# A change to a kernel

A Trainium2 kernel in raw Bass. Each change is traced through the code before it is run; then its result is given, and at the end why.

## The inputs

From the reference program:

~~~python
D_MODEL = 1024
BATCH = 1
SEQ = 512
DEPTH = 1
DEC_BATCH = 8
DEC_SEQ = 4
PAST_LEN = 2048
PAGE_SIZE = 128
HEAD_DIM = 64
N_MLSTM_HEADS = 8
N_NSA_HEADS = 8
N_KV_HEADS = 2
GQ = N_NSA_HEADS // N_KV_HEADS
MLSTM_W = N_MLSTM_HEADS * HEAD_DIM
NSA_W = N_NSA_HEADS * HEAD_DIM
MIX_WIDTH = MLSTM_W + NSA_W
KV_W = N_KV_HEADS * HEAD_DIM
MLSTM_CHUNK = 64
MLSTM_CONV = 4
CMP_BLOCK = 32
SEL_BLOCK = 64
SEL_TOPK = 16
WINDOW = 512
NSA_QBLOCK = 64
N_BUCKETS = 32
MAX_DISTANCE = 128
D_FF = 2688
FFN_CONV = 3
ALPHA = (2.0 * DEPTH) ** 0.25
BETA = (8.0 * DEPTH) ** -0.25
LN_EPS = 1e-5
IN_SIZES = (2 * MLSTM_W, MLSTM_W, MLSTM_W, N_MLSTM_HEADS, N_MLSTM_HEADS,
            NSA_W, KV_W, KV_W, KV_W, KV_W, KV_W, KV_W, 3 * N_NSA_HEADS)
IN_WIDTH = sum(IN_SIZES)
kernel_name = "hymba_mlstm_nsa_convffn_decode_step"
~~~

The reference program's inputs, by name, type and shape:

~~~text
x_prompt: float32 [1, 512, 1024]
x_sample: float32 [8, 4, 1024]
cache_nsa_kv: float32 [160, 128, 4, 2, 64]
cache_win_kv: float32 [8, 512, 2, 2, 64]
state_mlstm_c: float32 [8, 8, 64, 64]
state_mlstm_n: float32 [8, 8, 64]
state_mlstm_m: float32 [8, 8]
state_mlstm_conv: float32 [8, 3, 1024]
state_ffn_conv: float32 [8, 2, 5376]
page_table: int32 [8, 16]
w_in: float32 [1024, 3368]
b_in: float32 [3368]
mlstm_conv_w: float32 [4, 1024]
mlstm_conv_b: float32 [1024]
mlstm_norm_w: float32 [512]
nsa_pool_w: float32 [2, 32, 2]
rel_bias: float32 [32, 8]
w_out: float32 [1024, 1024]
ln1_w: float32 [1024]
ln1_b: float32 [1024]
w_up: float32 [1024, 5376]
b_up: float32 [5376]
ffn_conv_w: float32 [3, 5376]
ffn_conv_b: float32 [5376]
w_down: float32 [2688, 1024]
b_down: float32 [1024]
ln2_w: float32 [1024]
ln2_b: float32 [1024]
~~~

## The kernel

This version passes the check below. Parts that the changes do not touch are left out, as marked.

~~~python
import math
from contextlib import ExitStack
import numpy as np
import concourse.bass as bass
from concourse import mybir
F32 = mybir.dt.float32
F32R = mybir.dt.float32r
I32 = mybir.dt.int32
ALU = mybir.AluOpType
ACT = mybir.ActivationFunctionType
AX = mybir.AxisListType.X
D = 1024
KD = D // 128
T = 512
QT = T // 128
NB, TS = 8, 4
SG, GROUPS = 4, 2
ROWS = 32
NS = NB * TS
NT = T + NS
HALF = T // 2
H, HD = 8, 64
NG, GQ = 2, 4
ZT = 27
UP = 42
FT = UP // 2
# ... lines 27 to 31 left out
QUADS = PAGES // 4
SETS = 1 + QUADS
V_RING = 4
# ... lines 35 to 41 stand in the diff
WIN = 512
ALPHA = 2.0 ** 0.25
# ... lines 44 to 48 left out
Z_G, Z_NQ = 0, 1
Z_SK, Z_WK, Z_SV, Z_WV, Z_CK, Z_CV = 5, 6, 7, 8, 9, 10
Z_MQ, Z_MK, Z_MO, Z_MV = 11, 15, 19, 23
G_I, G_F, G_N = 0, 32, 64
def table(*widths):
    at, n = {}, 0
    for name, w in widths:
        at[name] = (n, w)
        n += w
# ... lines 58 to 64 stand in the diff
                  ("rowsel", 256))
NREL = 640
# ... lines 67 to 161 left out
def layer(nc, a):
    with ExitStack() as ctx:
        def sb(name, shape, dt=F32):
            return ctx.enter_context(nc.sbuf_tensor(name, shape, dt))
        def sem(name):
# ... lines 167 to 173 stand in the diff
                ("mixt", [128, KD, NT]),
                ("arena", [128, 11296]))]
        with ExitStack() as scope:
# ... lines 177 to 182 stand in the diff
        smem = sb("smem", [128, 2 * SCW])
        gfx = sb("gfx", [64, NT])
        gf = gfx[0:8, :]
        dsc = sb("dsc", [128, 1256])
# ... lines 187 to 195 left out
        s4 = sb("s4", [128, 32])
        var = sb("var", [128, 32])
        epsc = sb("epsc", [128, 1])
        sm = sb("sm", [128, 72])
        wpad = sb("wpad", [128, NG * (4 + 80 + 2 * CW)])
# ... lines 201 to 206 stand in the diff
            n, w = C128[name]
            return cst[:, n:n + w]
# ... lines 209 to 211 left out
        def vec(name, i, p0=0, p1=128):
            n = COL[name][0] + i
            return col[p0:p1, n:n + 1]
# ... lines 215 to 217 left out
        ident, causal, avg, ones = k128("ident"), k128("causal"), k128("avg"), k128("ones")
# ... lines 219 to 225 left out
        hm = dsc[:, 0:192].rearrange("p (n c) -> p n c", n=8)
        mc = dsc[:, 192:408].rearrange("p (n c) -> p n c", n=8)
# ... lines 228 to 234 stand in the diff
        rows = mixt[0:40, 0:4, :].rearrange("p k c -> p (k c)")[:, 0:2048].rearrange("p (s c) -> p s c", s=2)
# ... lines 236 to 239 left out
        def by_block(ap):
            return ap.rearrange("p (n c) -> p n c", c=128)
# ... lines 242 to 263 left out
        kcp = work[:, 3840:3856]
        mxs = work[:, 3856:3872].rearrange("p (n g) -> p n g", g=NG)
        den = work[:, 3872:3896]
        cmx = work[:, 3896:3904]
# ... lines 268 to 282 stand in the diff
        pages = arena[:, 8224:11296].rearrange("p (s c) -> p s c", s=PAGE_RING)
        vkey = arena[:, 8224:11296].rearrange("p (k s c) -> p k s c", k=6, s=SG)
        score = smem[:, :].rearrange("p (g c) -> p g c", g=GROUPS)
        pts = [k128("onehot")[:, 0:512], k128("maskw")]
# ... lines 287 to 299 left out
        st = sm[:, 40:56]
        gr = sm[:, 56:64]
        def wide(t, n=KD):
# ... lines 303 to 320 stand in the diff
        conv_done, silu_done = sem("conv_done"), sem("silu_done")
# ... lines 322 to 324 left out
        rel_sb, rel_out, tb_in = sem("rel_sb"), sem("rel_out"), sem("tb_in")
# ... lines 326 to 339 left out
        np_pv = sem("np_pv")
# ... lines 341 to 360 stand in the diff
        pg_used, nd_z, nd_qb, nd_pp, nd_pe = (sem(n) for n in ("pg_used", "nd_z", "nd_qb", "nd_pp", "nd_pe"))
# ... lines 362 to 375 left out
        def by_sequence(buf, n, width):
            at = buf.shape[2] - NB * width
            return buf[:, n % buf.shape[1], at:at + NB * width].rearrange("p (b t) -> p b t", b=NB)
        def bc(ap, n):
            return ap.unsqueeze(len(ap.shape)).broadcast_to(list(ap.shape) + [n])
# ... lines 381 to 383 left out
        I_OUT, I_UP, I_DOWN = ZT, ZT + KD, ZT + KD + UP
        def high(eng, out, src):
            return eng.activation(out, src, ACT.Copy)
        def low(eng, out, src, hi):
            return eng.tensor_tensor(out, src, hi.bitcast(F32), ALU.subtract)
# ... lines 389 to 452 left out
        def stream(eng, kind, part, issued, g, i, h):
            if h == 0 and g < GROUPS:
                done = ring_item(g, i, 1 if i < 0 else 3) + 1
# ... lines 456 to 475 left out
        def _(sp):
            def load_weights(i):
# ... lines 478 to 480 left out
                sp.dma_start(wring[:, i % RING, 0:width], w[n]).then_inc(w_land[i % RING], 16)
            for k in range(KD // 2):
                sp.dma_start(xt[:, 2 * k:2 * k + 2, :], a["xt"][:, 2 * k:2 * k + 2, :]).then_inc(xin[k], 16)
# ... lines 484 to 491 left out
            sp.wait_ge(consts, NCONST)
            for n in range(ZT):
# ... lines 494 to 497 left out
                if n == Z_CV + 2:
                    sp.wait_ge(z_dve, Z_CV)
                    sp.dma_start(a["out_zkv"], zt[:, Z_SK:Z_SK + 6, :]).then_inc(stored, 16)
                if n == Z_MO + 1:
                    sp.wait_ge(conv_done, 8)
# ... lines 503 to 508 stand in the diff
            sp.dma_start(ctv, a["ct"]).then_inc(sd_in, 16)
            sp.dma_start(ntv, a["nt"]).then_inc(sd_in, 16)
            sp.wait_ge(w_used, ZT)
            sp.dma_start(n0, a["n0"]).then_inc(sd_in, 16)
            for i in range(I_OUT, I_OUT + RING):
                load_weights(i)
            sp.wait_ge(ml_ce, QT)
            sp.dma_start(a["out_c_p"], carried[:, QT % 2]).then_inc(st_cp, 16)
            sp.wait_ge(sd_dve, 4)
            sp.dma_start(a["out_m_s"], s32[:, 24:32]).then_inc(stored, 16)
            sp.wait_ge(sd_cn, 4)
            sp.dma_start(a["out_c_s"], ctv).then_inc(st_cs, 16)
            sp.wait_ge(sd_end, 1)
            sp.dma_start(a["out_n_s"], n0).then_inc(st_n, 16)
            sp.wait_ge(sd_end, 2)
            sp.wait_ge(st_cs, 16)
            sp.wait_ge(stored, 64)
            sp.dma_start(a["out_win_s"], a["win"][:, TS:, :]).then_inc(stored, 16)
            sp.dma_start(hf, a["hf"]).then_inc(hist, 16)
            sp.wait_ge(np_mx, QT)
            for k in range(KD):
# ... lines 530 to 539 stand in the diff
                sp.wait_ge(s, 16)
        @block.gpsimd
        def _(pool):
# ... lines 543 to 590 left out
            for t in range(4):
                c3 = ctv[:, t, :].rearrange("p (b e) -> p b e", b=NB)
                pool.tensor_tensor(c3, c3, bc(scb[:, 8 * t:8 * t + 8], HD), ALU.mult).then_inc(sd_cm, 1)
            pool.wait_ge(st_cp, 16)
            pool.memset(scp, 0.0).then_inc(np_z, 1)
# ... lines 596 to 617 stand in the diff
                step(act, "act", ins)
            def constant(dst, name):
                act.dma_start(dst if name in ("ohp", "hm", "m0") else dst[tuple(slice(None) for _ in dst.shape)],
# ... lines 621 to 626 left out
            for k in range(KD):
                act.wait_ge(xin[k // 2], 16)
                high(act, arena_hi[:, k, :], xt[:, k, :]).then_inc(x_hi, 1)
# ... lines 630 to 633 left out
            def silu(n):
# ... lines 635 to 637 left out
                act.activation(zt[:, Z_MQ + n, T:NT].rearrange("p (b t) -> p b t", b=NB),
                               by_sequence(tq, n, 7)[:, :, 0:TS], ACT.Silu).then_inc(silu_done, 1)
            def conv_rows(m):
# ... lines 641 to 646 left out
                us = u[:, 515:571].rearrange("p (b t) -> p b t", b=NB)
# ... lines 648 to 652 left out
            def sigmoid_rows(n):
                if n == Z_G:
                    dst, src, b = gsig[:, :], q4[n % 2][G_N:G_N + 24], vec("b_in", n, G_N, G_N + 24)
                else:
                    dst, src, b = zt[:, n, :], q4[n % 2], vec("b_in", n)
# ... lines 658 to 683 left out
            def cmp_keys_t(p):
                t = bundle("cmp_keys", p)
                for g in range(NG):
                    q = slice(64 * g, 64 * g + 64)
                    for s in range(SG):
                        last = act.activation(kct[q, s].rearrange("p (u k c) -> p u k c", u=QUADS, k=4),
# ... lines 690 to 746 left out
            for n in range(ZT):
# ... lines 748 to 762 left out
                if n == Z_G:
                    act.wait_ge(g_pre, 1)
                    link(act.activation(lnb[:, :], gf, ACT.Abs))
                    link(act.activation(lnb[:, :], lnb[:, :], ACT.Exp, scale=-1.0))
# ... lines 767 to 774 stand in the diff
                for _, half in steps[2:]:
                    decode_half(*half)
            for i in range(QT + 1):
                n = 128 if i < QT else NS
                act.wait_ge(tok_t, 3 * i + 2)
                act.activation(tk[0:n, i, :], bank[5][0:n, :], ACT.Copy, scale=QS).then_inc(tok_k_ev, 1)
                act.wait_ge(tok_t, 3 * i + 3)
                act.activation(tkv[0:n, i, :, :].rearrange("p k c -> p (k c)"), bank[7][0:n, :],
                               ACT.Copy).then_inc(tok_k_ev, 1)
# ... lines 784 to 787 left out
            act.activation(var[:, :], var[:, :], ACT.Sqrt, bias=epsc[:, :], scale=1.0 / HD).then_inc(ml_sd, 1)
# ... lines 789 to 793 left out
            act.activation(at_sb, bank[4][0:32, 0:256], ACT.Copy).then_inc(sd_at, 1)
# ... lines 795 to 814 left out
            def probs_t(m):
# ... lines 816 to 818 left out
                for g in range(NG):
                    act.wait_ge(np_t, NG * m + g + 1)
                    act.activation(ptb[:, m % 2, g, 0:w], bank[4 + g][:, 0:w], ACT.Copy).then_inc(np_te, 1)
# ... lines 822 to 839 left out
            act.wait_ge(np_mx, QT)
# ... lines 841 to 847 stand in the diff
                act.wait_ge(ln_d, shifted_rows(base // KD, m))
                if m >= 2:
                    act.wait_ge(ln_a, (KD - 1) * (base // KD) + m - 1)
# ... lines 851 to 888 stand in the diff
                act.wait_ge(f_conv, 2 * i + 1)
                t = tf[:, 2 * i % 4, 0:560]
                act.activation(t, t, ACT.Gelu_apprx_tanh).then_inc(f_gelu, 1)
            def gated_hi(i):
                act.wait_ge(f_done, i + 1)
# ... lines 894 to 919 stand in the diff
                        gated_hi(n // 2 - 1)
            gated_hi(FT - 1)
            for m in range(KD):
                if m == 1:
                    shifted(1)
                    squared(KD, 0)
                for c in range(DOWN_PARTS):
                    i = I_DOWN + DOWN_PARTS * m + c
                    if i + 2 < len(ITEMS):
# ... lines 929 to 940 stand in the diff
                step(dve, "dve", ins)
            split_lo(dve, 0)
            for k in range(KD):
                dve.wait_ge(x_hi, k + 1)
                low(dve, xt_lo[:, k, :], xt[:, k, :], arena_hi[:, k, :]).then_inc(x_lo, 1)
# ... lines 946 to 969 left out
            def gates_in():
                dve.wait_ge(w_used, Z_G + 1)
                dve.wait_ge(gl_set, 2)
                for dst, p in ((gi, G_I), (gf, G_F)):
                    src, b = q4[Z_G % 2][p:p + 8], vec("b_in", Z_G, p, p + 8)
                    dve.tensor_scalar(dst[:, 0:T].rearrange("p (c t) -> p c t", c=2), src[:, :, 0:HALF], b, None, ALU.add)
                    last = dve.tensor_scalar(dst[:, T:NT], src[:, 1, HALF:HALF + NS], b, None, ALU.add)
# ... lines 977 to 1016 left out
            def sample_queries():
                dve.wait_ge(nd_z, 1)
                dve.wait_ge(z_dve, 4)
                for g in range(NG):
                    p = slice(64 * g, 64 * g + 64)
                    last = dve.tensor_copy(qb[p, :, 16 * g:16 * g + 16].rearrange("p b (j q) -> p b j q", j=GQ),
# ... lines 1023 to 1102 left out
            def to_mix(p):
                dve.wait_ge(nd_o, 2 * p + 2)
                for h in range(NG):
                    q = slice(64 * h, 64 * h + 64)
                    last = dve.tensor_copy(mixd[q, p].rearrange("p j (s q) -> p s j q", s=SG),
# ... lines 1108 to 1330 left out
            for t in range(4):
                last = dve.scalar_tensor_tensor(out=mixt[:, t, T:NT], in0=bank[4][:, 32 * t:32 * t + 32],
# ... lines 1333 to 1404 left out
            for k in range(KD):
                dve.wait_ge(m_hi, k + 1)
                low(dve, mixt_lo[:, k, :], mixt[:, k, :], arena_hi[:, k, :]).then_inc(m_lo, 1)
            def residual(base, m):
                t = xt[:, m, :]
                if base == 0:
                    if m == 0:
                        dve.wait_ge(xin2, 16 * KD)
# ... lines 1413 to 1420 stand in the diff
                dve.wait_ge(w_used, I_OUT + m + 1 if base == 0 else I_DOWN + DOWN_PARTS * (m + 1))
                t = xt[:, m, :]
                t2, p = t[:, 0:T].rearrange("p (c t) -> p c t", c=2), q4[m % 2]
                if base == 0 and m == 0:
                    dve.scalar_tensor_tensor(out=t2, in0=t2, scalar=ALPHA, in1=p[:, :, 0:HALF], op0=ALU.mult, op1=ALU.add)
                    dve.scalar_tensor_tensor(out=t[:, T:NT], in0=t[:, T:NT], scalar=ALPHA, in1=p[:, 1, HALF:HALF + NS],
                                             op0=ALU.mult, op1=ALU.add).then_inc(ln_d, 1)
                else:
# ... lines 1429 to 1470 stand in the diff
                residual(0, m)
                added(0, m)
# ... lines 1473 to 1480 stand in the diff
            def gate(i):
                dve.wait_ge(f_gelu, i + 1)
                dve.wait_ge(f_conv, 2 * i + 2)
                t1, t2 = tf[:, 2 * i % 4, :], tf[:, (2 * i + 1) % 4, :]
                s1, s2 = (by_sequence(tf, n, 6)[:, :, 0:TS] for n in (2 * i, 2 * i + 1))
                dve.tensor_tensor(zt[:, i, 0:T], t1[:, 0:T], t2[:, 0:T], ALU.mult)
# ... lines 1487 to 1526 stand in the diff
                    gate(n // 2 - 1)
                    if n >= 4:
                        gated_lo(n // 2 - 2)
# ... lines 1530 to 1538 stand in the diff
                    if i + 2 < len(ITEMS):
                        split_lo(dve, i + 2)
                added(KD, m)
# ... lines 1542 to 1556 stand in the diff
                for c in range(parts):
                    i = first + c
                    pe.wait_ge(w_lo, i + 1)
                    for k in range(kt):
                        kk = c * kt + k
                        if split is not None:
                            pe.wait_ge(split, kk + 1)
                        wh = whi[:, i % 2, 128 * k:128 * k + 128]
                        wl = wring_r[:, i % RING, 128 * k:128 * k + 128]
                        end = kk == parts * kt - 1
                        for n, (w, x) in enumerate(((wh, hi(kk)), (wh, lo(kk)), (wl, hi(kk)))):
                            pe.matmul(out[:, 0, 0:HALF], w, x[:, 0:HALF], start=(kk == 0 and n == 0),
                                      stop=(end and n == 2))
                            mm = pe.matmul(out[:, 1, 0:width - HALF], w, x[:, HALF:width],
                                           start=(kk == 0 and n == 0), stop=(end and n == 2))
                        if k == kt - 1:
                            mm.then_inc(w_used, 1)
                        for at, what, args in between:
                            if at == kk:
                                what(*args)
            def by_k(t):
                return lambda k: t[:, k, :]
# ... lines 1579 to 1592 left out
            def copied(*name):
# ... lines 1594 to 1957 left out
            def output(i, h, v, probs, start=False, stop=False):
                p, j = slice(64 * (h // 4), 64 * (h // 4) + 64), h % 4
                return pe.matmul(bank[6][p, 128 * j:128 * j + 128], v, probs, start=start, stop=stop,
                                 skip_group_check=True)
# ... lines 1962 to 2012 left out
                        cmp_transposed(i + 1)
# ... lines 2014 to 2026 stand in the diff
                if m >= 3:
                    pe.wait_ge(ln_d, shifted_rows(0, m - 2))
                project(q4[m % 2], I_OUT + m, 1, by_k(arena_hi), by_k(mixt_lo), KD, m_lo if m == 0 else None,
                        [(3, first_mean, (0,))] if m == 1 else ())
            def down_tile(m):
                if m == 2:
                    pe.wait_ge(ln_d, unshifted(1))
                elif m >= 3:
                    pe.wait_ge(ln_d, shifted_rows(1, m - 2))
                else:
                    pe.wait_ge(f_u, UP - 1 + m)
# ... lines 2038 to 2042 left out
            for n in range(UP):
# ... lines 2044 to 2064 stand in the diff
    qk, v, o, i, f, nq = start[0:6]
    gates = [-1] * 128
# ... lines 2067 to 2138 left out
def kernel(**inputs):
# ... lines 2140 to 2158 left out
    fc = o["fconv"].transpose(1, 0, 2).reshape(-1, 18)[inv]
# ... lines 2160 to 2167 left out
~~~

## The check

Each version is built for the chip and then run in the instruction-level simulator with its race detector on. The run must end, and the outputs must be finite and agree with the reference within bounds. A version can fail by a data race, a semaphore race, a deadlock, NaN or inf, wrong values, a read of memory that it has not written, or a refusal by the build. The simulator fills memory that was never written with NaN and refuses most reads of bytes that still belong to an earlier tile. The race detector takes semaphore waits and drains, with what follows from them, as order. Queue order serves between TensorE's matmuls and transposes, except in the row-tile case below; on another engine it does not order a compute instruction's write after an earlier compute instruction's read, whatever the distance. It also counts as data races, when nothing orders them, two engines on one PSUM bank and 32-partition quadrant, reads included; two matmuls from different row tiles of one tiling mode into one bank and quadrant; and two Pool instructions in which different Q7 cores both read or both write the same 16 partitions, the cores being counted from each operand's start partition. A wait on an engine's compute instruction covers its earlier compute instructions. Most reads of SBUF or PSUM bytes last written under another tensor's name are refused, padding included.

## Change 1, to the kernel above

~~~diff
--- before.py
+++ after.py
@@ -35,7 +35,6 @@
 FIRST, TAIL = 5, 21
 CW = 44
 PAIRS, LAG = QT * 2 * GQ, 2
-RAW, POOLED = 5, 6
 SCW = PAST + NB * TS
 POOL_PAGES = 160
 NBLK, TOPK = 32, 16
@@ -58,7 +57,6 @@
     return at, n
 COL, NCOL = table(("b_in", ZT), ("mconv_w", 32), ("mconv_b", 8), ("norm_w", 4), ("ln1_w", 8), ("ln1_b", 8),
                   ("b_up", UP), ("fconv_w", 3 * UP), ("fconv_b", UP), ("b_down", 8), ("ln2_w", 8), ("ln2_b", 8))
-LAST_ORDER = (0, 6, 1, 2, 7, 3, 4, 5)
 C128, NC128 = table(("ident", 128), ("causal", 128), ("avg", 128), ("ones", 128), ("hblk", 8), ("onehot", 580),
                       ("maskw", 512), ("maskn", 64), ("jsum", 128), ("headmask", 8), ("kvmask", 2))
 C32, NC32 = table(("trib", 32), ("selend", 32), ("selb", 8), ("bm", 8), ("maskb", 32),
@@ -167,7 +165,7 @@
             return ctx.enter_context(nc.semaphore(name))
         def large(suffix, dt):
             return [(name + suffix, shape, dt) for name, shape in (
-                ("xt", [128, KD, NT]),
+                ("xt", [128, KD, NT + 2]),
                 ("zt", [128, ZT, NT]),
                 ("wring", [128, RING, 1024]),
                 ("whi", [128, 2, 1024]),
@@ -177,6 +175,8 @@
             xt_r, zt_r, wring_r, whi, mixt_r, arena_r = (
                 scope.enter_context(nc.sbuf_tensor(*t)) for t in large("_r", F32R))
         xt, zt, wring, whi_f, mixt, arena = (sb(*t) for t in large("", F32))
+        raw_lo, work = xt_r, xt[:, :, :].rearrange("p k c -> p (k c)")
+        xt_r, xt = (t[:, :, 0:NT] for t in (xt_r, xt))
         cst = sb("cst", [128, NC128])
         c32 = sb("c32", [32, NC32])
         col = sb("col", [128, NCOL])
@@ -201,6 +201,7 @@
         relp = sb("relp", [128, 136])
         ptab = sb("ptab", [1, 128], I32)
         relrow = nc.dram_tensor("relrow", (H, 128, NREL), F32, kind="Internal")
+        relone = nc.dram_tensor("relone", (H, NREL), F32, kind="Internal")
         q4 = [ctx.enter_context(nc.psum_tensor(f"q{i}", [128, 2, 512], F32)) for i in range(4)]
         bank = [q4[i // 2][:, i % 2, :] for i in range(8)]
         def k128(name):
@@ -228,7 +229,6 @@
         ohp = smem[0:32, 2700:2700 + 2 * NREL]
         ctv = smem[:, 0:2048].rearrange("p (c n) -> p c n", c=4)
         vexp = smem[0:32, 2048:4096].rearrange("p (s c) -> p s c", s=4)
-        work = xt[:, :, :].rearrange("p k c -> p (k c)")
         comb = work[:, 0:520].rearrange("p (q t e) -> p q t e", q=2, t=4)
         sq = work[:, 520:1032].rearrange("p (h d) -> p h d", h=H)
         carried = work[:, 1040:1560].rearrange("p (s t e) -> p s t e", s=2, t=4)
@@ -268,15 +268,16 @@
         gsc = work[:, 3904:3912]
         dens = den[:, 8:].rearrange("p (n g) -> p n g", g=NG)
         shift, total, squares, sq_m = (smem[:, NT * n:NT * n + NT] for n in range(4))
-        mean, rstd = arena[:, 6000:6000 + NT], arena[:, 6600:6600 + NT]
-        scaled = [arena[:, 7200 + 600 * n:7200 + 600 * n + NT] for n in range(2)]
+        mean, rstd = dsc[:, 0:NT], dsc[:, NT:2 * NT]
+        spare = cst[:, C128["onehot"][0]:]
+        scaled = [spare[:, 600 * n:600 * n + NT] for n in range(2)]
         tf = smem[:, 0:2248].rearrange("p (s c) -> p s c", s=4)
         hf = smem[:, 2248:2248 + 672].rearrange("p (n c) -> p n c", n=UP)
         fc = smem[:, 2920:2920 + 756].rearrange("p (n c) -> p n c", n=UP)
         uf = zt[:, 21:27, :].rearrange("p k c -> p (k c)")[:, 0:2248].rearrange("p (s c) -> p s c", s=4)
         s32 = whi_f[0:32, 1, 864:1024]
         sc8 = sb("sc8", [8, 8])
-        rowsum = sb("rowsum", [128, 2, 2])
+        rowsum, tok5 = sm[:, 40:42], sm[:, 44:49]
         sw, biasw, ptw = arena[:, 4352:4896], arena[:, 4896:5408], arena[:, 5408:5920]
         qb = arena[:, 5920:6176].rearrange("p (b m) -> p b m", b=NB)
         vring = arena[:, 6176:8224].rearrange("p (k s c) -> p k s c", k=V_RING, s=SG)
@@ -303,18 +304,18 @@
             return t[:, 0:n * NT].rearrange("p (k c) -> p k c", k=n)
         xt_lo, mixt_lo, zt_lo = xt_r, mixt_r, zt_r
         arena_hi = wide(arena_r)
-        x1_hi = mixt_lo
-        f_hi_arena = wide(arena_r, FT - 1)
+        raw_hi = arena_r[:, 12 * NT:12 * NT + KD * (NT + 2)].rearrange("p (k c) -> p k c", k=KD)
+        f_hi_arena = wide(arena_r, 12)
         f_hi_last = zt_r[:, 21:27, :].rearrange("p k c -> p (k c)")[:, 2256:2256 + NT]
-        raw_hi, raw_lo = (zt_r[:, :, :].rearrange("p k c -> p (k c)")[:, n:n + KD * (NT + 2)]
-                          .rearrange("p (k c) -> p k c", k=KD) for n in (3 * NT, 3 * NT + KD * (NT + 2)))
         def f_hi_of(i):
-            return f_hi_arena[:, i, :] if i < FT - 1 else f_hi_last
+            if i < KD:
+                return mixt_r[:, i, :]
+            return f_hi_arena[:, i - KD, :] if i < FT - 1 else f_hi_last
         consts = sem("consts")
         xin = [sem(f"x_part{k}") for k in range(KD // 2)]
         w_hi, w_lo = sem("w_hi"), sem("w_lo")
         x_hi, x_lo, m_hi, m_lo = sem("x_hi"), sem("x_lo"), sem("m_hi"), sem("m_lo")
-        y_hi, y_lo, f_hi, f_lo = sem("y_hi"), sem("y_lo"), sem("f_hi"), sem("f_lo")
+        f_hi, f_lo = sem("f_hi"), sem("f_lo")
         w_land = [sem(f"w_land{i}") for i in range(RING)]
         w_used = sem("w_used")
         z_act, z_dve = sem("z_act"), sem("z_dve")
@@ -341,20 +342,21 @@
         st_cp, st_n, st_cs = sem("st_cp"), sem("st_n"), sem("st_cs")
         np_mx = sem("np_mx")
         xin2, hist = sem("xin2"), sem("hist")
-        ln_d, ln_q, ln_a, ln_y, ln_nd, ln_np = (sem(n) for n in ("ln_d", "ln_q", "ln_a", "ln_y", "ln_nd", "ln_np"))
+        ln_d, ln_q, ln_a, ln_y, ln_u = (sem(n) for n in ("ln_d", "ln_q", "ln_a", "ln_y", "ln_u"))
         ln_pe, ln_act, ln_dve = sem("ln_pe"), sem("ln_act"), sem("ln_dve")
         rw_hi, rw_lo, rw_u = sem("rw_hi"), sem("rw_lo"), sem("rw_u")
+        f_u, f_one, f_conv, f_gelu, f_done, f_last = (sem(n) for n in (
+            "f_u", "f_one", "f_conv", "f_gelu", "f_done", "f_last"))
         def unshifted(n):
             return (KD + 1) * n + 1
         def shifted_rows(n, m):
             return (KD + 1) * n + m + 2
-        MEANS = {"first": 1, "all": 2, "squares": 3}
-        STEPS = {"shift": 1, "mean2": 2, "mean": 3, "root": 4}
-        def summed(n, what):
-            return 3 * n + MEANS[what]
-        def stat(n, what):
-            return 4 * n + STEPS[what]
-        f_u, f_conv, f_gelu, f_done = (sem(n) for n in ("f_u", "f_conv", "f_gelu", "f_done"))
+        PE_STAT = {"first": 1, "mean": 2, "tokens": 3, "spread": 4}
+        ACT_STAT = {"shift": 1, "root": 2, "copied": 3}
+        def pe_stat(n, what):
+            return 4 * n + PE_STAT[what]
+        def act_stat(n, what):
+            return 3 * n + ACT_STAT[what]
         pg_land = [sem(f"pg_land{i}") for i in range(PAGE_RING)]
         v_land = [sem(f"v_land{i}") for i in range(V_RING)]
         wv_land = sem("wv_land")
@@ -503,6 +505,8 @@
                     sp.dma_start(a["out_mconv"], mc).then_inc(stored, 16)
                     sp.dma_start(a["out_m_p"], lnb[:, T - 1:T]).then_inc(stored, 16)
             sp.wait_ge(rel_out, 16)
+            sp.dma_start(relrow.ap(), relone.ap().unsqueeze(1).broadcast_to([H, 128, NREL])).then_inc(rel_out, 16)
+            sp.wait_ge(rel_out, 32)
             sp.wait_ge(nd_mx, GROUPS)
             shifted = bass.AP(tensor=relrow, offset=127, ap=[[NREL - 1, 128], [128 * NREL, H], [1, 512]])
             sp.dma_start(tb, shifted).then_inc(tb_in, 16)
@@ -530,10 +534,10 @@
                 sp.dma_start(xt[:, k, :], a["xt"][:, k, :]).then_inc(xin2, 16)
             for i in range(I_OUT + RING, len(ITEMS)):
                 load_weights(i)
-            sp.wait_ge(f_conv, UP)
+            sp.wait_ge(f_last, UP)
             sp.dma_start(a["out_fconv"], fc).then_inc(stored, 16)
-            for n, m in enumerate(LAST_ORDER):
-                sp.wait_ge(ln_y, KD + n + 1)
+            for m in range(KD):
+                sp.wait_ge(ln_y, m + 1)
                 sp.dma_start(a["out_y"][:, m, :], xt[:, m, :]).then_inc(stored, 16)
             sp.wait_ge(stored, 16 * (6 + KD))
             for s in (st_cp, st_n, st_cs):
@@ -596,22 +600,11 @@
             pool.wait_ge(np_mx, QT)
             pool.wait_ge(hist, 16)
             pool.memset(uf[:, :, 0:2], 0.0).then_inc(prep, 1)
-            def centred(m):
-                pool.tensor_tensor(xt[:, m, :], xt[:, m, :], mean, ALU.subtract).then_inc(ln_np, 1)
-            def unit(at, m):
-                pool.wait_ge(ln_np, at)
-                pool.tensor_tensor(xt[:, m, :], xt[:, m, :], rstd, ALU.mult).then_inc(ln_np, 1)
-            pool.wait_ge(ln_act, stat(0, "mean"))
-            pool.wait_ge(ln_dve, 2)
-            for m in range(POOLED):
-                centred(m)
-                unit(2 * m + 1, m)
-            pool.wait_ge(ln_act, stat(1, "mean"))
-            for m in range(POOLED, KD):
-                centred(m)
-            pool.wait_ge(ln_dve, 4)
-            for m in range(POOLED, KD):
-                unit(POOLED + m + 1, m)
+            for n in range(UP):
+                pool.wait_ge(f_u, n + 1)
+                pool.tensor_copy(fc[:, n, 0:2], uf[:, n % 4, 512:514])
+                pool.tensor_copy(fc[:, n, 2:18].rearrange("p (b t) -> p b t", b=NB),
+                                 by_sequence(uf, n, 6)[:, :, 4:6]).then_inc(f_last, 1)
         @block.scalar
         def _(act):
             def link(ins):
@@ -767,8 +760,7 @@
                     act.activation(lnb[:, :], lnb[:, :], ACT.Ln, bias=1.0).then_inc(g_ln, 1)
                 if n == 4:
                     act.wait_ge(rel_sb, 1)
-                    act.dma_start(relrow.ap(), ohp[0:8, NREL:2 * NREL].unsqueeze(1).broadcast_to([8, 128, NREL])) \
-                        .then_inc(rel_out, 16)
+                    act.dma_start(relone.ap(), ohp[0:8, NREL:2 * NREL]).then_inc(rel_out, 16)
                     act.wait_ge(g_col, 1)
                     act.activation(emp[:, 0:32], gcol[:, 32:64], ACT.Exp, scale=-1.0)
                     act.activation(emp[:, 64:160], emp[:, 64:160], ACT.Exp).then_inc(g_em, 1)
@@ -841,7 +833,7 @@
             for k in range(KD):
                 high(act, arena_hi[:, k, :], mixt[:, k, :]).then_inc(m_hi, 1)
             def shifted(n):
-                act.wait_ge(ln_pe, summed(n, "first"))
+                act.wait_ge(ln_pe, pe_stat(n, "first"))
                 act.activation(shift[:, 0:T].rearrange("p (c t) -> p c t", c=2), q4[2][:, :, 0:HALF], ACT.Copy, scale=float(KD))
                 act.activation(shift[:, T:NT], q4[2][:, 1, HALF:HALF + NS], ACT.Copy, scale=float(KD)).then_inc(ln_act, 1)
             def squared(base, m):
@@ -851,38 +843,20 @@
                 act.activation(squares if m == 0 else sq_m, xt[:, m, :], ACT.Square).then_inc(ln_q, 1)
             def raw_high(m):
                 act.activation(raw_hi[:, m, 0:NT], xt[:, m, :], ACT.Identity, scale=vec("ln1_w", m)).then_inc(rw_hi, 1)
-            def statistics(n):
-                act.wait_ge(ln_pe, summed(n, "all"))
-                act.activation(shift[:, 0:T].rearrange("p (c t) -> p c t", c=2), q4[2][:, :, 0:HALF], ACT.Square)
-                act.activation(shift[:, T:NT], q4[2][:, 1, HALF:HALF + NS], ACT.Square).then_inc(ln_act, 1)
-                act.activation(mean[:, 0:T].rearrange("p (c t) -> p c t", c=2), q4[2][:, :, 0:HALF], ACT.Copy)
-                act.activation(mean[:, T:NT], q4[2][:, 1, HALF:HALF + NS], ACT.Copy).then_inc(ln_act, 1)
+            def root(n):
                 act.wait_ge(ln_dve, 2 * n + 1)
-                act.activation(rstd, rstd, ACT.Sqrt, bias=epsc[:, :]).then_inc(ln_act, 1)
-            def affine(n, w, b, m, done, at):
-                act.wait_ge(done, at)
-                act.activation(xt[:, m, :], xt[:, m, :], ACT.Identity, bias=vec(b, m), scale=vec(w, m)).then_inc(ln_y, 1)
-            def affine_high(m):
-                affine(m, "ln1_w", "ln1_b", m, *((ln_np, 2 * m + 2) if m < POOLED else (ln_nd, m - POOLED + 1)))
-                act.wait_ge(ln_y, m + 1)
-                high(act, x1_hi[:, m, :], xt[:, m, :]).then_inc(y_hi, 1)
+                act.activation(tok5[:, :], tok5[:, :], ACT.Sqrt, bias=epsc[:, :]).then_inc(ln_act, 1)
             for m in range(KD):
                 if m == 1:
                     shifted(0)
                     squared(0, 0)
-                    ones_w, ones_b = (col[:, COL[name][0]:COL[name][0] + KD] for name in ("ln1_w", "ln1_b"))
-                    high(act, raw_hi[:, :, NT], ones_w)
-                    high(act, raw_hi[:, :, NT + 1], ones_b).then_inc(rw_hi, 1)
                     raw_high(0)
+                    high(act, raw_hi[:, :, NT], col[:, COL["ln1_w"][0]:COL["ln1_w"][0] + KD])
+                    high(act, raw_hi[:, :, NT + 1], col[:, COL["ln1_b"][0]:COL["ln1_b"][0] + KD]).then_inc(rw_hi, 1)
                 split_hi(act, I_OUT + m + 2)
                 if m >= 1:
-                    if m == KD - 1:
-                        act.wait_ge(ln_d, shifted_rows(0, m))
-                        raw_high(m)
-                        squared(0, m)
-                    else:
-                        squared(0, m)
-                        raw_high(m)
+                    squared(0, m)
+                    raw_high(m)
             act.wait_ge(hist, 16)
             act.wait_ge(prep, 4)
             def gelu(i):
@@ -894,26 +868,29 @@
                 high(act, f_hi_of(i), zt[:, i, :]).then_inc(f_hi, 1)
             for n in range(UP):
                 if n == 0:
-                    statistics(0)
+                    root(0)
                 split_hi(act, I_UP + n + 2)
+                if n == 0:
+                    act.wait_ge(ln_pe, pe_stat(0, "mean"))
+                    act.activation(mean[:, 0:T].rearrange("p (c t) -> p c t", c=2), q4[2][:, :, 0:HALF], ACT.Copy)
+                    act.activation(mean[:, T:NT], q4[2][:, 1, HALF:HALF + NS], ACT.Copy)
+                    act.wait_ge(ln_pe, pe_stat(0, "spread"))
+                    act.activation(rstd[:, 0:T], bank[6], ACT.Copy)
+                    act.activation(rstd[:, T:NT], bank[7][:, 0:NS], ACT.Copy).then_inc(ln_act, 1)
                 if n >= 4:
                     act.wait_ge(f_conv, n - 3)
-                u = uf[:, n % 4, :]
+                    act.wait_ge(f_last, n - 3)
+                    act.wait_ge(f_done, (n - 4) // 2 + 1)
+                u, b, t = uf[:, n % 4, :], rowsum[:, n % 2:n % 2 + 1], scaled[n % 2]
                 us = by_sequence(uf, n, 6)
                 act.activation(us[:, :, 0:2], hf[:, n, :].rearrange("p (b t) -> p b t", b=NB), ACT.Copy)
-                if n < RAW:
-                    act.wait_ge(rw_u, n + 1)
-                    b, t = rowsum[:, n % 2, 1:2], scaled[n % 2]
-                    act.activation(u[:, 2:514], t[:, 0:T], ACT.Identity, bias=b)
-                    act.activation(us[:, :, 2:6], t[:, T:NT].rearrange("p (b t) -> p b t", b=NB), ACT.Identity,
-                                   bias=b).then_inc(f_u, 1)
-                else:
-                    act.activation(u[:, 2:514].rearrange("p (c t) -> p c t", c=2), q4[n % 2][:, :, 0:HALF],
-                                   ACT.Identity, bias=vec("b_up", n))
-                    act.activation(us[:, :, 2:6], q4[n % 2][:, 1, HALF:HALF + NS].rearrange("p (b t) -> p b t", b=NB),
-                                   ACT.Identity, bias=vec("b_up", n)).then_inc(f_u, 1)
-                for m in {1: (0, 1), 2: (2, 3), 3: (4, 5, 6, 7)}.get(n, ()):
-                    affine_high(m)
+                act.wait_ge(rw_u, n + 1)
+                act.activation(u[:, 2:514], t[:, 0:T], ACT.Identity, bias=b, scale=-1.0)
+                act.activation(us[:, :, 2:6], t[:, T:NT].rearrange("p (b t) -> p b t", b=NB), ACT.Identity,
+                               bias=b, scale=-1.0).then_inc(f_u, 1)
+                act.wait_ge(f_u, n + 1)
+                act.activation(tf[:, n % 4, 0:560], u[:, 0:560], ACT.Identity, bias=vec("fconv_b", n),
+                               scale=vec("fconv_w", n)).then_inc(f_one, 1)
                 if n % 2 == 1:
                     gelu(n // 2)
                     if n >= 3:
@@ -929,12 +906,12 @@
                         split_hi(act, i + 2)
                 if m >= 1:
                     squared(KD, m)
-            statistics(1)
-            for n, m in enumerate(LAST_ORDER):
-                if m < POOLED:
-                    affine(n, "ln2_w", "ln2_b", m, ln_nd, KD - POOLED + m + 1)
-                else:
-                    affine(n, "ln2_w", "ln2_b", m, ln_np, 2 * POOLED + m - POOLED + 3)
+            act.activation(s4[:, 0:1], epsc[:, :], ACT.Sqrt)
+            root(1)
+            for m in range(KD):
+                act.wait_ge(ln_u, m + 1)
+                act.activation(xt[:, m, :], xt[:, m, :], ACT.Identity, bias=vec("ln2_b", m),
+                               scale=vec("ln2_w", m)).then_inc(ln_y, 1)
         @block.vector
         def _(dve):
             def link(ins):
@@ -1413,8 +1390,11 @@
                     else:
                         link(dve.scalar_tensor_tensor(out=t, in0=t, scalar=ALPHA, in1=shift, op0=ALU.mult, op1=ALU.subtract))
                 else:
-                    link(dve.tensor_tensor(t, xt_lo[:, m, :].bitcast(F32), x1_hi[:, m, :].bitcast(F32), ALU.add))
-                    link(dve.tensor_scalar(t, t, ALPHA, vec("b_down", m), ALU.mult, ALU.add))
+                    link(dve.tensor_tensor(t, raw_lo[:, m, 0:NT].bitcast(F32), raw_hi[:, m, 0:NT].bitcast(F32), ALU.add))
+                    link(dve.tensor_tensor(t, t, rstd, ALU.mult))
+                    link(dve.scalar_tensor_tensor(out=t, in0=mean, scalar=vec("ln1_w", m), in1=t, op0=ALU.mult,
+                                                  op1=ALU.subtract))
+                    link(dve.tensor_scalar(t, t, -ALPHA, var[:, m:m + 1], ALU.mult, ALU.add))
                     if m >= 1:
                         link(dve.tensor_tensor(t, t, shift, ALU.subtract))
             def added(base, m):
@@ -1429,42 +1409,40 @@
                     dve.tensor_tensor(t2, t2, p[:, :, 0:HALF], ALU.add)
                     dve.tensor_tensor(t[:, T:NT], t[:, T:NT], p[:, 1, HALF:HALF + NS], ALU.add).then_inc(ln_d, 1)
             def first_shifted(base):
-                dve.wait_ge(ln_act, stat(base // KD, "shift"))
+                dve.wait_ge(ln_act, act_stat(base // KD, "shift"))
                 dve.wait_ge(ln_d, unshifted(base // KD))
                 dve.tensor_tensor(xt[:, 0, :], xt[:, 0, :], shift, ALU.subtract).then_inc(ln_d, 1)
+                dve.wait_ge(ln_d, shifted_rows(base // KD, 0))
             def sums(base, m):
                 dve.wait_ge(ln_d, shifted_rows(base // KD, m))
-                link(dve.tensor_tensor(total, xt[:, 0, :] if m == 1 else total, xt[:, m, :], ALU.add))
+                link(dve.tensor_tensor(total, total, xt[:, m, :], ALU.add))
             def sums_of_squares(base, m):
                 dve.wait_ge(ln_q, base + m + 1)
                 dve.tensor_tensor(squares, squares, sq_m, ALU.add).then_inc(ln_a, 1)
                 dve.wait_ge(ln_a, (KD - 1) * (base // KD) + m)
             def raw_low(m):
-                dve.wait_ge(rw_hi, m + 2)
+                dve.wait_ge(rw_hi, m + 1 if m == 0 else m + 2)
                 dve.scalar_tensor_tensor(out=raw_lo[:, m, 0:NT], in0=xt[:, m, :], scalar=vec("ln1_w", m),
                                          in1=raw_hi[:, m, 0:NT].bitcast(F32), op0=ALU.mult,
                                          op1=ALU.subtract).then_inc(rw_lo, 1)
             def variance(n):
-                dve.wait_ge(ln_act, stat(n, "mean2"))
-                dve.wait_ge(ln_pe, summed(n, "squares"))
-                dve.tensor_tensor(rstd[:, 0:T].rearrange("p (c t) -> p c t", c=2), q4[3][:, :, 0:HALF],
-                                  shift[:, 0:T].rearrange("p (c t) -> p c t", c=2), ALU.subtract)
-                dve.tensor_tensor(rstd[:, T:NT], q4[3][:, 1, HALF:HALF + NS], shift[:, T:NT], ALU.subtract).then_inc(ln_dve, 1)
+                dve.wait_ge(ln_pe, pe_stat(n, "tokens"))
+                link(dve.tensor_copy(var[:, 8:13], bank[6][:, 0:5]))
+                link(dve.tensor_tensor(var[:, 8:13], var[:, 8:13], var[:, 8:13], ALU.mult))
+                dve.tensor_tensor(tok5[:, :], bank[7][:, 0:5], var[:, 8:13], ALU.subtract).then_inc(ln_dve, 1)
             def inverse(n):
-                dve.wait_ge(ln_act, stat(n, "root"))
-                dve.reciprocal(rstd, rstd).then_inc(ln_dve, 1)
-                dve.wait_ge(ln_dve, 2 * n + 2)
-            def centred(m):
-                return dve.tensor_tensor(xt[:, m, :], xt[:, m, :], mean, ALU.subtract)
-            def unit(m):
-                dve.tensor_tensor(xt[:, m, :], xt[:, m, :], rstd, ALU.mult).then_inc(ln_nd, 1)
-            def normalised_low(m):
-                dve.wait_ge(y_hi, m + 1)
-                low(dve, xt_lo[:, m, :], xt[:, m, :], x1_hi[:, m, :]).then_inc(y_lo, 1)
+                dve.wait_ge(ln_act, act_stat(n, "root"))
+                link(dve.reciprocal(tok5[:, :], tok5[:, :]))
+                dg = scaled[0]
+                dve.tensor_tensor(by_block(dg[:, 0:T]), ident.unsqueeze(1).broadcast_to([128, 4, 128]),
+                                  bc(tok5[:, 0:4], 128), ALU.mult)
+                dve.tensor_tensor(dg[:, T:NT], ident[:, 128 - NS:128], tok5[:, 4:5].broadcast_to([128, NS]),
+                                  ALU.mult).then_inc(ln_dve, 1)
             for m in range(KD):
                 if m == 1:
                     first_shifted(0)
-                    dve.wait_ge(rw_hi, 1)
+                    link(dve.tensor_copy(total, xt[:, 0, :]))
+                    dve.wait_ge(rw_hi, 2)
                     for c, name in ((NT, "ln1_w"), (NT + 1, "ln1_b")):
                         low(dve, raw_lo[:, :, c], col[:, COL[name][0]:COL[name][0] + KD], raw_hi[:, :, c])
                     raw_low(0)
@@ -1473,8 +1451,8 @@
                 split_lo(dve, I_OUT + m + 2)
                 if m >= 1:
                     sums(0, m)
+                    sums_of_squares(0, m)
                     raw_low(m)
-                    sums_of_squares(0, m)
             def gated_lo(i):
                 dve.wait_ge(f_hi, i + 1)
                 low(dve, zt_lo[:, i, :], zt[:, i, :], f_hi_of(i)).then_inc(f_lo, 1)
@@ -1487,40 +1465,31 @@
                 dve.tensor_tensor(zt[:, i, T:NT].rearrange("p (b t) -> p b t", b=NB), s1, s2,
                                   ALU.mult).then_inc(f_done, 1)
             def scaled_rows(n):
-                p, r, t = q4[n % 2], rowsum[:, n % 2, :], scaled[n % 2]
+                p, t = q4[n % 2], scaled[n % 2]
                 dve.wait_ge(w_used, I_UP + n + 1)
+                if n == 0:
+                    dve.wait_ge(ln_act, act_stat(0, "copied"))
                 if n >= 2:
                     dve.wait_ge(f_u, n - 1)
-                dve.tensor_scalar(r[:, 0:1], p[:, 1, HALF + NS:HALF + NS + 1], -1.0, None, ALU.mult)
-                link(dve.tensor_scalar(r[:, 1:2], p[:, 1, HALF + NS + 1:HALF + NS + 2], vec("b_up", n), None, ALU.add))
+                c1 = p[:, 1, HALF + NS:HALF + NS + 1]
+                dve.tensor_scalar(rowsum[:, n % 2:n % 2 + 1], p[:, 1, HALF + NS + 1:HALF + NS + 2], vec("b_up", n), None,
+                                  ALU.add)
                 dve.scalar_tensor_tensor(out=t[:, 0:T].rearrange("p (c t) -> p c t", c=2),
-                                         in0=mean[:, 0:T].rearrange("p (c t) -> p c t", c=2), scalar=r[:, 0:1],
-                                         in1=p[:, :, 0:HALF], op0=ALU.mult, op1=ALU.add)
-                link(dve.scalar_tensor_tensor(out=t[:, T:NT], in0=mean[:, T:NT], scalar=r[:, 0:1],
-                                              in1=p[:, 1, HALF:HALF + NS], op0=ALU.mult, op1=ALU.add))
+                                         in0=mean[:, 0:T].rearrange("p (c t) -> p c t", c=2), scalar=c1,
+                                         in1=p[:, :, 0:HALF], op0=ALU.mult, op1=ALU.subtract)
+                link(dve.scalar_tensor_tensor(out=t[:, T:NT], in0=mean[:, T:NT], scalar=c1,
+                                              in1=p[:, 1, HALF:HALF + NS], op0=ALU.mult, op1=ALU.subtract))
                 dve.tensor_tensor(t, t, rstd, ALU.mult).then_inc(rw_u, 1)
             for n in range(UP):
                 if n == 0:
                     variance(0)
                     inverse(0)
-                    dve.wait_ge(ln_act, stat(0, "mean"))
-                for m in {4: (6, 7)}.get(n, ()):
-                    normalised_low(m)
                 split_lo(dve, I_UP + n + 2)
-                if n < RAW:
-                    scaled_rows(n)
-                for m in {0: (6,), 1: (7,)}.get(n, ()):
-                    link(centred(m))
-                    unit(m)
-                for m in {2: (0, 1), 3: (2, 3, 4, 5)}.get(n, ()):
-                    normalised_low(m)
-                dve.wait_ge(f_u, n + 1)
+                scaled_rows(n)
+                dve.wait_ge(f_one, n + 1)
                 u, t = uf[:, n % 4, :], tf[:, n % 4, 0:560]
-                link(dve.tensor_scalar(t, u[:, 0:560], vec("fconv_w", n), vec("fconv_b", n), ALU.mult, ALU.add))
                 link(dve.scalar_tensor_tensor(out=t, in0=u[:, 1:561], scalar=vec("fconv_w", UP + n),
                                               in1=t, op0=ALU.mult, op1=ALU.add))
-                dve.tensor_copy(fc[:, n, 0:2], u[:, 512:514])
-                dve.tensor_copy(fc[:, n, 2:18].rearrange("p (b t) -> p b t", b=NB), by_sequence(uf, n, 6)[:, :, 4:6])
                 dve.scalar_tensor_tensor(out=t, in0=u[:, 2:562], scalar=vec("fconv_w", 2 * UP + n),
                                          in1=t, op0=ALU.mult, op1=ALU.add).then_inc(f_conv, 1)
                 if n % 2 == 0 and n >= 2:
@@ -1530,9 +1499,13 @@
             gate(FT - 1)
             gated_lo(FT - 2)
             gated_lo(FT - 1)
+            dve.tensor_scalar(var[:, 0:8], col[:, COL["ln1_b"][0]:COL["ln1_b"][0] + KD], ALPHA, None, ALU.mult)
+            link(dve.tensor_tensor(mean, mean, rstd, ALU.mult))
+            link(dve.tensor_tensor(var[:, 0:8], var[:, 0:8], col[:, COL["b_down"][0]:COL["b_down"][0] + KD], ALU.add))
             for m in range(KD):
                 if m == 1:
                     first_shifted(KD)
+                    link(dve.tensor_copy(total, xt[:, 0, :]))
                 residual(KD, m)
                 for c in range(DOWN_PARTS):
                     i = I_DOWN + DOWN_PARTS * m + c
@@ -1542,15 +1515,21 @@
                 if 1 <= m < KD - 1:
                     sums(KD, m)
                     sums_of_squares(KD, m)
-            dve.wait_ge(ln_act, stat(1, "mean"))
-            for m in (0, 1):
-                link(centred(m))
+            def centred(m):
+                dve.tensor_tensor(xt[:, m, 0:T].rearrange("p (c t) -> p c t", c=2),
+                                  xt[:, m, 0:T].rearrange("p (c t) -> p c t", c=2), q4[2][:, :, 0:HALF], ALU.subtract)
+                link(dve.tensor_tensor(xt[:, m, T:NT], xt[:, m, T:NT], q4[2][:, 1, HALF:HALF + NS], ALU.subtract))
+            dve.wait_ge(ln_pe, pe_stat(1, "mean"))
+            centred(0)
             variance(1)
-            for m in range(2, POOLED):
-                link(centred(m))
+            centred(1)
             inverse(1)
-            for m in range(POOLED):
-                unit(m)
+            for m in range(2, KD):
+                centred(m)
+            dve.wait_ge(ln_pe, pe_stat(1, "spread"))
+            for m in range(KD):
+                dve.tensor_tensor(xt[:, m, 0:T], xt[:, m, 0:T], bank[6], ALU.mult)
+                dve.tensor_tensor(xt[:, m, T:NT], xt[:, m, T:NT], bank[7][:, 0:NS], ALU.mult).then_inc(ln_u, 1)
         @block.tensor
         def _(pe):
             def project(out, first, parts, hi, lo, kt, split=None, between=(), width=NT):
@@ -2014,13 +1993,23 @@
             def average(src, out, first=True, last=True):
                 pe.matmul(out[:, 0, 0:HALF], avg, src[:, 0:HALF], start=first, stop=last)
                 return pe.matmul(out[:, 1, 0:HALF + NS], avg, src[:, HALF:NT], start=first, stop=last)
+            def token_means(src, out, first=True, last=True):
+                for j, t in enumerate((0, 128, 256, 384, NT - 128)):
+                    mm = pe.matmul(out[:, j:j + 1], src[:, t:t + 128], avg[:, 0:1], start=(first and j == 0), stop=last,
+                                   skip_group_check=True)
+                return mm
             def first_mean(n):
                 pe.wait_ge(ln_d, unshifted(n))
                 average(xt[:, 0, :], q4[2]).then_inc(ln_pe, 1)
             def means():
                 pe.wait_ge(ln_a, KD - 1)
+                token_means(total, bank[6])
                 average(total, q4[2]).then_inc(ln_pe, 1)
-                average(squares, q4[3]).then_inc(ln_pe, 1)
+                token_means(squares, bank[7]).then_inc(ln_pe, 1)
+            def spread(n):
+                pe.wait_ge(ln_dve, 2 * n + 2)
+                pe.matmul(bank[6], ones, scaled[0][:, 0:T], start=True, stop=True)
+                pe.matmul(bank[7][:, 0:NS], ones, scaled[0][:, T:NT], start=True, stop=True).then_inc(ln_pe, 1)
             def out_tile(m):
                 if m == 2:
                     pe.wait_ge(ln_d, unshifted(0))
@@ -2044,21 +2033,21 @@
                 if n < 2:
                     pe.wait_ge(ln_d, shifted_rows(0, KD - 2 + n))
                 else:
-                    pe.wait_ge(rw_u if n - 2 < RAW else f_u, n - 1)
-                if n < RAW:
-                    project(q4[n % 2], I_UP + n, 1, by_k(raw_hi), by_k(raw_lo), KD, rw_lo if n == 0 else None,
-                            [(5, means, ())] if n == 0 else (), NT + 2)
-                else:
-                    project(q4[n % 2], I_UP + n, 1, by_k(x1_hi), by_k(xt_lo), KD, y_lo if n == RAW else None)
+                    pe.wait_ge(f_u, n - 1)
+                project(q4[n % 2], I_UP + n, 1, by_k(raw_hi), by_k(raw_lo), KD, rw_lo if n == 0 else None,
+                        {0: [(4, means, ())], 1: [(2, spread, (0,))]}.get(n, ()), NT + 2)
             for m in range(KD):
                 down_tile(m)
             pe.wait_ge(ln_a, 2 * KD - 3)
             average(total, q4[2], last=False)
+            token_means(total, bank[6], last=False)
+            token_means(squares, bank[7], last=False)
             pe.wait_ge(ln_d, shifted_rows(1, KD - 1))
             average(xt[:, KD - 1, :], q4[2], first=False).then_inc(ln_pe, 1)
-            average(squares, q4[3], last=False)
+            token_means(xt[:, KD - 1, :], bank[6], first=False)
             pe.wait_ge(ln_q, 2 * KD)
-            average(sq_m, q4[3], first=False).then_inc(ln_pe, 1)
+            token_means(sq_m, bank[7], first=False).then_inc(ln_pe, 1)
+            spread(1)
 def feature_columns():
     groups = [2 * 512, 512, 512, 8, 8, 512] + [128] * 6 + [24]
     start = np.cumsum([0] + groups)
~~~

### Trace

1. The diff in order.
- `RAW`, `POOLED`, `LAST_ORDER` go.
- `xt` becomes `[128, KD, NT + 2]`. `raw_lo` is the full `xt_r`, `work` the full flat `xt`, and `xt`, `xt_r` are cut to NT.
- `relone` (DRAM) is new.
- `mean`, `rstd` move to `dsc`, `scaled` to `cst` from "onehot", `rowsum`, `tok5` to `sm`.
- `raw_hi` sits in `arena_r` at 12*NT. `f_hi_of` uses `mixt_r` for i < 8, then 12 arena rows.
- Semaphores: `ln_u`, `f_one`, `f_last` are added, and the stat counts are 4 per layer on PE and 3 on ACT.
- SP: relrow broadcast from relone; waits on `f_last` and `ln_y`.
- Pool: fc copies replace the normalisation.
- ACT, DVE: the raw path for all 42 up tiles, per-token variance, a new residual.
- PE: `token_means`, `spread`, in banks 6 and 7.

2. Ranges. NT = 544. `mean` and `rstd` end at 1088 of 1256. `spare` holds 580+512+64+128+8+2 = 1294 columns, and `scaled[1]` ends at 1144. f_hi arena rows end at 12*544 = 6528, where `raw_hi` starts; it ends at 6528+8*546 = 10896 of 11296. Index i-KD runs 0..11 and i = 20 goes to `f_hi_last`. `tok5` 44:49 and `rowsum` 40:42 are disjoint. SBUF growth is 64 bytes less the old rowsum.

3. Does `raw_lo` in place destroy rows of `xt` still wanted? `xt_r` occupies the bytes of `xt`. For m >= 1, DVE runs `sums(0, m)`, `sums_of_squares(0, m)`, then `raw_low(m)`, which waits `rw_hi` >= m+2. ACT issues `squared(0, m)` before `raw_high(m)`, and a wait on a compute instruction covers earlier compute instructions of that engine. For m = 0: `first_shifted` waits for the shift, which follows PE's `first_mean` read; `total` is copied from row 0 under a link; then `rw_hi` >= 2 covers `squared(0, 0)`, `raw_high(0)` and both extra columns. PE's later averages of layer 0 read `total` and `squares`, not `xt`. Closed.

4. Names and padding. Columns 544 and 545 of `raw_lo` are written by `low(dve, raw_lo[:, :, c], ...)` under `xt_r`, before `raw_low(0)` increments `rw_lo`; PE waits `rw_lo` >= kk+1. Columns 0:NT are also written under `xt_r`. `raw_hi` is written in full under `arena_r`. `residual(KD, m)` reads both under those names and writes `xt`, whose later readers use `xt`. `f_hi_of(0..7)` is written and read as `mixt_r`. No unwritten byte appears.

5. relone. ACT's DMA brings `rel_out` to 16, SP waits, issues the broadcast, waits 32, then reads relrow. The second DMA starts only after the first's full 16, so no count mixes. That matches the Trainium skill's DMA page, which gives only the full completion semaphore as order between DMAs.

6. Statistics counts. PE layer 0: first 1, mean 2, tokens 3, spread 4; layer 1: 5 to 8. In the tail, `average(xt[:, KD - 1, :])` gives 6, `token_means(sq_m)` 7, spread 8. ACT: shift 1, root 2, copied 3, then 4, 5. `ln_dve`: 1, 2, 3, 4. `ln_a` ends at 7 and 13, as `2 * KD - 3` asks.

7. Does `token_means` lose columns? Five matmuls write columns 0..4 of one bank, `start` only at j = 0 of the first call. By the Trainium skill's PSUM page the start clears the bank's bits and a later write without it overwrites a clear column and adds to a set one. So columns 1..4 are overwritten first, and the tail's second call adds. Tokens 0,128,256,384 and 416 are the bases; the fifth column's partitions 96..127 hold tokens 512..543, and `ident[:, 128 - NS:128]` selects exactly these.

8. Startup cycle? PE tile 0 runs `means` after kk = 4, needing `ln_a` 7, which DVE gives before `raw_low(7)`. DVE's variance and ACT's root follow. ACT's `split_hi(I_UP + 2)` needs only tile 0 used. Tile 1 runs `spread` after kk = 2, on `ln_dve` 2. ACT copies, `ln_act` reaches 3, and `scaled_rows(0)` overwrites `scaled[0]` only after that. No cycle.

9. Up loop. n = 0: `rw_u` 1, ACT writes uf, `f_u` 1, then `tf[0]`, `f_one` 1; DVE finishes `f_conv` 1. n = 4: ACT waits `f_conv` 1, `f_last` 1, `f_done` 1; gate(0) is issued by DVE at n = 2 after gelu(0) at ACT's n = 1. n = 6 needs `f_done` 2, from DVE's n = 4. n = 41 needs `f_last` 38 and `f_done` 19. Each is produced earlier. `scaled_rows(n)` waits `f_u` n-1, so the slot's reader n-2 is finished; PE waits the same count before refilling the bank. tf overlaps `total` and `squares`, but `f_u` 1 follows spread, hence PE's reads.

10. Operands and arithmetic. `scalar=c1` lies in PSUM beside `in1` in PSUM; the Trainium skill allows one tensor input from PSUM and does not count pointer scalars. t = (mean*c1 - p)*rstd, and ACT with scale -1 plus bias gives p*r - mean*c1*r + b. The residual gives mean*r*w - x*w*r, then times -ALPHA plus ALPHA*ln1_b + b_down, with sign right. `mean` becomes mean*rstd only after the up loop, under a link.

11. Pool copies read uf after `f_u` and ACT's overwrite waits `f_last`; all operands start at partition 0, and SP stores fc after `f_last` 42.

12. Tail. `centred(0)` reads banks 4 and 5 after the mean while PE writes 6 and 7. Row 7 changes only after tokens. `variance(1)` reads banks 6 and 7 after tokens; spread writes them after `ln_dve` 4; the products follow spread. ACT's `s4[:, 0:1]` write is a warm-up whose earlier readers are largely unprinted but belong to the mixer phase.

13. The riskiest new access is `raw_low` over `xt`, closed by sums first and by `rw_hi` m+2 covering `squared`. Last readers of `dsc`, `cst` and the arena in left-out lines remain a small residue; the printed waits (`hist`, `np_mx`) stand before the new writes on ACT. The forecast is a pass.

Verdict before the run: it passes the check (chance of passing: 79 in 100).

### Result

The version passed the check.

## Why change 1 passed

A near version failed with a data race:

~~~text
PsumBankConflict: PSUM bank conflict (core 0): DVE READ(q1) and the earlier Activation READ(q1) both use PSUM bank 3, partitions 0-31, and nothing orders them: the earlier instruction is Activation instruction #398 and engine DVE is only synchronized with Activation instructions through #397.
Prior Instruction I-5427 : ACT Activation out=[dt.float32@sm_set+41:[[72, 128], [1, 1]]] in=[dt.float32@q1_set+801:[[1024, 128], [1, 1]], dt.float32@col_set+88:[[321, 128], [1, 1]], 1, 0] func=ActivationFunctionType.Identity 
[cut]
~~~

From that version to this one:

~~~diff
--- before.py
+++ after.py
@@ -871,6 +871,4 @@
                     root(0)
                 split_hi(act, I_UP + n + 2)
-                act.activation(rowsum[:, n % 2:n % 2 + 1], q4[n % 2][:, 1, HALF + NS + 1:HALF + NS + 2], ACT.Identity,
-                               bias=vec("b_up", n))
                 if n == 0:
                     act.wait_ge(ln_pe, pe_stat(0, "mean"))
@@ -886,5 +884,5 @@
                 u, b, t = uf[:, n % 4, :], rowsum[:, n % 2:n % 2 + 1], scaled[n % 2]
                 us = by_sequence(uf, n, 6)
-                link(act.activation(us[:, :, 0:2], hf[:, n, :].rearrange("p (b t) -> p b t", b=NB), ACT.Copy))
+                act.activation(us[:, :, 0:2], hf[:, n, :].rearrange("p (b t) -> p b t", b=NB), ACT.Copy)
                 act.wait_ge(rw_u, n + 1)
                 act.activation(u[:, 2:514], t[:, 0:T], ACT.Identity, bias=b, scale=-1.0)
@@ -1475,4 +1473,6 @@
                     dve.wait_ge(f_u, n - 1)
                 c1 = p[:, 1, HALF + NS:HALF + NS + 1]
+                dve.tensor_scalar(rowsum[:, n % 2:n % 2 + 1], p[:, 1, HALF + NS + 1:HALF + NS + 2], vec("b_up", n), None,
+                                  ALU.add)
                 dve.scalar_tensor_tensor(out=t[:, 0:T].rearrange("p (c t) -> p c t", c=2),
                                          in0=mean[:, 0:T].rearrange("p (c t) -> p c t", c=2), scalar=c1,
~~~

The place where the near version broke was the row-sum column of the up tile. In `scaled_rows(n)` DVE reads columns `HALF + NS` and `HALF + NS + 1` of `q4[n % 2]`, both in the second bank of that tile. In this version DVE also makes the bias: `dve.tensor_scalar(rowsum[:, n % 2:n % 2 + 1], p[:, 1, HALF + NS + 1:HALF + NS + 2], vec("b_up", n), ...)`. One engine then does all reading of the up tile's bank, after `dve.wait_ge(w_used, I_UP + n + 1)`.

For the up tile's results ACT reads only SBUF: `rowsum` and `scaled`, behind `act.wait_ge(rw_u, n + 1)`. That count comes from the last DVE instruction of `scaled_rows(n)`, so it covers the earlier `tensor_scalar`. The overwrite two tiles later stands after `dve.wait_ge(f_u, n - 1)`.

The near version let ACT read that PSUM column with `act.activation(rowsum..., q4[n % 2][:, 1, HALF + NS + 1:...])`. The message names that Activation read at q1 element 801, which is 512 + 256 + 32 + 1, and a DVE read of the same bank 3, synchronized only through #397. The DVE reader is likely `scaled_rows(1)`. The rule, stated by the check and, for accesses at the same time, by the PSUM page, counts two engines on one bank and quadrant, when nothing orders them, as a conflict, reads included.

On a chip. No chip run of this version is shown, and a pass in the simulator leaves that open.

The trace in hindsight. The forecast was right. One clause of step 13 is false: `act.wait_ge(hist, 16)` stands after ACT's `raw_high` writes into the arena, so of the two printed waits only `np_mx` stands before those. The other steps hold as far as the printed lines show. The case turned on the row-sum read. Step 10 covered that area only for operand legality and sign: it noted `scalar=c1` in PSUM beside `in1`, but not which engines read banks 0 to 3 or the `rw_u` order that guards `rowsum`. Step 9 listed `rw_u` without that use. Step 12 did check banks 4 to 7 in the tail.

Recounted and holding: 1088 of 1256, 1294 and 1144 columns, 6528 and 10896 of 11296, PE counts to 8, ACT to 5, `ln_a` 7 and 13, `f_last` 38 and `f_done` 19 at n = 41.

Steps 12 and 13 left earlier readers of `s4`, `dsc`, `cst` and the arena to unprinted lines; the pass settles those for the simulator.

To carry over. When a small per-tile PSUM read is placed on an engine, check whether another engine reads the same bank and quadrant with no wait between them, since two reads conflict too.
